# A change to a kernel

A Trainium2 kernel in raw Bass. Each change is traced through the code before it is run; then its result is given, and at the end why.

## The inputs

From the reference program:

~~~python
D_MODEL = 1024
BATCH = 1
SEQ = 512
DEPTH = 2
N_META = 16
N_EVEN = (DEPTH + 1) // 2
N_ODD = DEPTH // 2
LRU_WIDTH = D_MODEL // 2
LRU_HEADS = 4
LRU_HEAD_DIM = LRU_WIDTH // LRU_HEADS
CONV_WIDTH = 4
LRU_C = 8.0
MLA_HEADS = 8
MLA_NOPE = 64
MLA_ROPE = 32
MLA_V = 64
MLA_Q_RANK = D_MODEL // 4
MLA_KV_RANK = D_MODEL // 8
ATTN_BLOCK = 128
EVEN_IN = 2 * LRU_WIDTH + MLA_Q_RANK + MLA_KV_RANK + MLA_ROPE
EVEN_MIX = LRU_WIDTH + MLA_HEADS * MLA_V
RET_HEADS = 4
RET_QK_DIM = D_MODEL // RET_HEADS
RET_V_DIM = 2 * RET_QK_DIM
RET_CHUNK = 128
RET_IN = 2 * RET_HEADS * RET_QK_DIM + 2 * RET_HEADS * RET_V_DIM
RET_MIX = RET_HEADS * RET_V_DIM
D_FF = 4 * D_MODEL
ROPE_BASE = 10000.0
DN_ALPHA = (2 * DEPTH) ** 0.25
DN_BETA = (8 * DEPTH) ** -0.25
EPS = 1e-5
NEG_INF = -1e30
N_MIXERS = 2
N_CONV_LAYERS = (DEPTH + N_MIXERS - 1) // N_MIXERS
N_ATTN_LAYERS = DEPTH // N_MIXERS
CONV_WIDTH_2 = 3
N_HEADS = 16
KV_LATENT = 128
N_IDX_HEADS = 8
IDX_DIM = 64
TOPK_MAX = 256
def setup_inputs(seed=0):
    out = dict(first_inputs(seed))
    for name, value in second_inputs(seed + 1).items():
        if name != "x":
            out[name + "_2"] = value
    return out
def setup_inputs(seed=0):
    import zlib
    import numpy as np
    out = dict(_drawn_inputs(seed))
    spreads = {}
    factors = {'ev_b_rg_a': 8.0,
     'ev_b_rg_x': 8.0,
     'ev_q_norm_g': 8.0,
     'ev_kv_norm_g': 8.0,
     'kv_norm_g_2': 8.0,
     'kidx_ln_g_2': 8.0,
     'kidx_ln_b_2': 8.0,
     'router_bg_2': 8.0,
     'router_be_2': 7.974}
    for name, (base, spread) in spreads.items():
        noise = np.random.default_rng([zlib.crc32(name.encode()), seed]).standard_normal(out[name].shape)
        drawn = base * np.exp(spread * noise) if base else spread * noise
        out[name] = __import__('jax').numpy.asarray(drawn.astype(out[name].dtype))
    for name, factor in factors.items():
        out[name] = (out[name] * factor).astype(out[name].dtype)
    return out
~~~

## The kernel

This version passes the check below. Parts that the changes do not touch are left out, as marked.

~~~python
import math
from contextlib import ExitStack, nullcontext
import numpy as np
import concourse.bass as bass
from concourse import mybir
F = mybir.dt.float32
FR = mybir.dt.float32r
U = mybir.dt.uint32
I = mybir.dt.int32
ALU = mybir.AluOpType
ACT = mybir.ActivationFunctionType
AX = mybir.AxisListType.X
# ... lines 13 to 19 left out
ARC = 17664
SPARE = 4112
TT = [(0, 128), (128, 128), (256, 128), (384, 128), (512, 16)]
# ... lines 23 to 35 left out
        self.at = {}
    def mark(self, *keys, by=1):
        self.n += by
        for k in keys:
            self.at[k] = self.n
        return self.sem, by
    def land(self, *keys):
        return self.mark(*keys, by=16)
# ... lines 44 to 61 left out
class Engine:
# ... lines 63 to 67 left out
    def wait_ge(self, sem, n):
        if not self.real or self.seen.get(sem.name, 0) >= n:
            return
        assert n > 0, sem.name
        self.e.wait_ge(sem, n)
        self.seen[sem.name] = n
# ... lines 74 to 95 left out
    def mset(self, o, v):
        return self.e.memset(o, v)
# ... lines 98 to 103 left out
    def dma(self, o, i):
        return self.e.dma_start(o, i)
# ... lines 106 to 125 left out
def program(nc, A, out):
    ctx = ExitStack()
    with ctx:
        def sb(name, shape, dt=F):
            return ctx.enter_context(nc.sbuf_tensor("sb_" + name, shape, dt))
        def signal(name):
            return Signal(ctx.enter_context(nc.semaphore("s_" + name)))
# ... lines 133 to 147 left out
        RT = place("ret", ARC + SPARE, F, 8448)
        RTR = place("ret_r", ARC + SPARE, FR, 8448)
# ... lines 150 to 198 left out
        Xd = nc.dram_tensor("x_rows", (512, 1024), F, kind="Internal").ap()
        Yd = nc.dram_tensor("y_rows", (1024, 1024), F, kind="Internal").ap()
        Bd = nc.dram_tensor("bias_rows", (16, 640), F, kind="Internal").ap()
        ident_in, const_in, vrow_in, rope_in, gate_in, grow_in = (
# ... lines 203 to 210 stand in the diff
        tb_in = [signal(f"tb{i}_in") for i in range(4)]
        y_in = [signal(f"y{i}_in") for i in range(4)]
        y0_in = [signal(f"ya{i}_in") for i in range(4)]
        xg_in = [signal(f"xg{i}_in") for i in range(NG)]
        yy_out = [signal(f"yy{i}_out") for i in range(3)]
        lse_in = [signal(f"lse{i}_in") for i in range(2)]
        ovw_in, ovx_in, ovy_out = ([signal(f"{n}{l}") for l in range(2)] for n in ("ovw_in", "ovx_in", "ovy_out"))
        summed, turned, gated, normed, scored, weighed, ranked, upped, downed = (
            signal("pe_" + n) for n in
            ("summed", "turned", "gated", "normed", "scored", "weighed", "ranked", "upped", "downed"))
        act_emptied, dve_emptied = signal("act_emptied"), signal("dve_emptied")
        w_hi, w_lo, x_hi, x_lo = (signal(n) for n in ("w_hi", "w_lo", "x_hi", "x_lo"))
        dve_init, dve_lru, dve_ln, dve_soft, dve_rot, dve_ret, dve_rows, dve_dsa, dve_route, dve_moe = (
            signal("dve_" + n) for n in
            ("init", "lru", "ln", "soft", "rot", "ret", "rows", "dsa", "route", "moe"))
        act_lru, act_ln, act_soft, act_ret, act_rows, act_dsa, act_moe = (
            signal("act_" + n) for n in ("lru", "ln", "soft", "ret", "rows", "dsa", "moe"))
        pool_lru, pool_ln, pool_rot, pool_rows, pool_moe = (
            signal("pool_" + n) for n in ("lru", "ln", "rot", "rows", "moe"))
        ov_pe, ov_act, ov_dve, ov_pool = ([signal(f"ov_{n}{l}") for l in range(2)] for n in ("pe", "act", "dve", "pool"))
# ... lines 231 to 237 stand in the diff
        U_ = {}
        def emptied(e, key):
            if key in act_emptied:
                e.wait_ge(*act_emptied[key])
# ... lines 242 to 301 left out
        def load(e, n):
# ... lines 303 to 309 left out
            for s in srcs:
                c = s.shape[2]
                e.dma(v[:, :, at:at + c], s).then_inc(*slot_in[n % NSLOT].land(n))
# ... lines 313 to 326 left out
        def split_hi(e):
            p = e.part
            if p == len(PARTS):
                return
            e.part += 1
            e.wait_ge(*loaded(PARTS[p][0]))
            if p >= NWS:
                e.wait_ge(*summed["part", p - NWS])
            e.acp(halves_of(p)[0], part_view(p)).then_inc(*w_hi.mark(p))
        def split_lo(e):
            p = e.part
            if p == len(PARTS):
                return
            e.part += 1
            hi, lo = halves_of(p)
            e.wait_ge(*w_hi[p])
            e.tt(lo, part_view(p), hi.bitcast(F), ALU.subtract).then_inc(*w_lo.mark(p))
# ... lines 344 to 407 left out
        ar.at = 13740
        rb, onehot, lut = ar.take(16)[0:32], ar.take(2, 320)[0:32], ar.take(2, 320)[0:16]
        def start_sp(e):
            e.dma(ident, A["c_mats"][:, 0:128]).then_inc(*ident_in.land("all"))
            X = A["x"][0]
            e.dma(xt[0:16, 0, :], A["meta_tokens"]).then_inc(*x_in[0].land())
            e.dma(xt[16:128, 0, :], X[0:112, :]).then_inc(*x_in[0].land("all"))
            for i in range(1, 4):
                e.dma(xt[:, i, :], X[128 * i - 16:128 * i + 112, :]).then_inc(*x_in[i].land("all"))
            e.dma(xt[0:16, 4, :], X[496:512, :]).then_inc(*x_in[4].land("all"))
            for n in range(2):
                load(e, n)
            e.dma(cst[:, 128:768], A["c_mats"][:, 128:768]).then_inc(*const_in.land())
            e.dma(cst[:, 768:1024], A["c_onesn"]).then_inc(*const_in.land("all"))
            e.dma(rb, A["rel_bias_2"]).then_inc(*lut_in.land())
            e.dma(onehot, A["c_onehot"].rearrange("p (a b) -> p a b", a=2)).then_inc(*lut_in.land("all"))
# ... lines 424 to 437 left out
        def tables_pe(e, side):
# ... lines 439 to 442 left out
            e.wait_ge(*lut_in["all"])
# ... lines 444 to 446 left out
        def start_act(e):
            e.wait_ge(*dve_init["vrow"])
            r = 0
            for name, n in VROWS:
# ... lines 451 to 456 left out
                e.dma(vrow[r:r + n, :], src).then_inc(*vrow_in.land("all"))
# ... lines 458 to 474 left out
        def start_dve(e):
            e.mset(vrow[:, :], 0.0).then_inc(*dve_init.mark("vrow"))
            e.mset(eps5, 1e-5).then_inc(*dve_init.mark())
            e.mset(eps6, 1e-6).then_inc(*dve_init.mark("eps"))
            e.mset(tmpA[:, :, :], 0.0).then_inc(*dve_init.mark("tmp"))
            for f in range(8):
# ... lines 481 to 488 left out
                e.tt(HS[:, 1, f, :], hT[:, f, :], HS[:, 0, f, :].bitcast(F), ALU.subtract).then_inc(*x_lo.mark(("x", f)))
# ... lines 490 to 495 left out
        def start_pool(e):
# ... lines 497 to 499 left out
            for i, name in enumerate(GROWS[2:4]):
                e.dma(sm[:, 320 + 8 * i:328 + 8 * i], A[name][0].rearrange("(p o) -> p o", o=8)).then_inc(*grow_in.land())
# ... lines 502 to 506 left out
            e.dma(Bd.rearrange("h (a b) -> h a b", a=2), lut).then_inc(*lut_out.land("all"))
# ... lines 508 to 527 left out
        def gates_pe(e, side, c):
            e.wait_ge(*gate_in["all"])
            e.wait_ge(*dve_lru["conv", c])
            for g, vv in (("r", va), ("i", vx)):
# ... lines 532 to 534 left out
                t.then_inc(*gated.mark((g, c)))
        def rms_pe(e, side, what):
# ... lines 537 to 542 left out
            t.then_inc(*normed.mark(("rms", what)))
# ... lines 544 to 570 left out
        def gates_act(e, c):
            for g, dst, name in (("r", RG, "ev_b_rg_a"), ("i", IG, "ev_b_rg_x")):
                e.wait_ge(*gated[g, c])
# ... lines 574 to 581 left out
        def rms_act(e, what):
            _, n, _, root = RMS[what]
            e.wait_ge(*normed["rms", what])
            e.act(halves(root), whole(U_["rms", what], T1), ACT.Sqrt, scale=1.0 / n, bias=eps5).then_inc(
                *act_emptied.mark(("rms", what)))
        def even_act(e):
# ... lines 588 to 592 left out
            for m in range(4, 11):
# ... lines 594 to 600 left out
                if m == 9:
                    e.wait_ge(*lut_out["all"])
# ... lines 603 to 687 left out
        def even_pool(e):
            e.wait_ge(*turned["vt"])
            e.dma(C96[0:96, :], A["c_rope96"][0]).then_inc(*rope_in.land())
# ... lines 691 to 710 left out
        ar.at = 0
        KT = ar.take(8, T1)
        ar.at = base0
# ... lines 714 to 716 left out
        ar.at = base0 + 8 * T1
# ... lines 718 to 767 left out
        def mla_pe(e, units):
# ... lines 769 to 780 left out
            for step, x in mla_order():
# ... lines 782 to 850 left out
                if step == "o":
# ... lines 852 to 861 left out
                    for j in ((0,), (1, 4), (2, 3))[c]:
                        q0, jn = 128 * j, TT[j][1]
# ... lines 864 to 872 left out
        def mla_act(e):
            for step, x in mla_order():
# ... lines 875 to 909 left out
                if step == "l":
# ... lines 911 to 915 left out
                    for i in range(4):
                        h = 4 * x + i
                        e.dma(QH[96:97, h, :], LROW[i:i + 1, x, :]).then_inc(
                            *lse_in[x].land(*(range(4 * x, 4 * x + 4) if i == 3 else [])))
                if step == "t":
# ... lines 921 to 923 left out
                    if h >= 2:
                        e.wait_ge(*weighed["mla", 3 * h - 4])
# ... lines 926 to 934 left out
                if step == "e":
                    e.wait_ge(*weighed["mla", 6 * x + 5])
                    e.acp(halves(HS[:, 0, 4 + x, :]), whole(U_["o", x], T1)).then_inc(*x_hi.mark(("mix0", 4 + x)))
        def mla_dve(e):
            e.mset(sm[:, 100:260], 1.0).then_inc(*dve_soft.mark())
            e.wait_ge(*dve_soft.now)
            for step, x in mla_order():
                if step == "mix":
                    e.wait_ge(*x_hi["mix0", x])
                    e.tt(HS[:, 1, x, :], XC[:, x, :], HS[:, 0, x, :].bitcast(F), ALU.subtract).then_inc(
# ... lines 945 to 952 left out
                if step == "rot":
                    e.wait_ge(*dve_emptied["qturn", x])
                    e.wait_ge(*pool_rot["q", x])
                    e.tt(QH[0:96, x, :], QH[0:96, x, :], rots[x % 2], ALU.add).then_inc(*dve_soft.mark(("q", x)))
                if step == "s":
                    these = blocks_of(step, x)
                    e.wait_ge(*scored["mla", these[-1]])
# ... lines 960 to 976 left out
                if step == "t":
                    u = U_["t", x]
                    e.wait_ge(*scored["t", x])
# ... lines 980 to 987 left out
                if step == "e":
                    hi, lo = HS[:, 0, 4 + x, :], HS[:, 1, 4 + x, :]
                    e.wait_ge(*x_hi["mix0", 4 + x])
                    e.tt(halves(lo), whole(U_["o", x], T1), halves(hi).bitcast(F), ALU.subtract).then_inc(
                        *dve_emptied.mark(("o", x)))
        def more_rows_pool(e, g):
            k = KT[96:128, 4 * g:4 * g + 4, :]
            e.mset(k, 0.0).then_inc(*pool_rot.mark())
            e.wait_ge(*pool_rot.now)
            e.mset(k[0:1], 1.0).then_inc(*pool_rot.mark(("krows", g)))
            e.wait_ge(*pool_rot["krows", g])
        def mla_pool(e):
            for step, x in mla_order():
                if step == "turn":
                    e.wait_ge(*turned["qturn", x])
                    e.tt(QH[0:96, x, :], QH[0:96, x, :], C96[0:96, :], ALU.mult).then_inc(*pool_rot.mark(("q", x)))
                    if x == 1:
                        e.wait_ge(*pool_rot["q", 1])
# ... lines 1006 to 1073 left out
        def raw_dve(e, l, m):
# ... lines 1075 to 1077 left out
            if ks:
                o, v = raw_vectors(l, 1, ks)
                e.tt(o, v, raw_vectors(l, 0, ks)[0].bitcast(F), ALU.subtract).then_inc(
                    *x_lo.mark(("raw vectors", l, ks[0])))
            e.stt(raw_of(l, 1, m)[:, 0:T], of_norm(hT[:, m, :], l), vec(g + "_g", 8 * c + m),
                  raw_of(l, 0, m)[:, 0:T].bitcast(F), ALU.mult, ALU.subtract).then_inc(*x_lo.mark(("raw", l, m)))
# ... lines 1084 to 1099 left out
        def normed_act(e, key, at, o, fn, signal, mark):
            e.wait_ge(*dve_ln["z", key])
            e.act(o, o, fn, scale=-1.0, bias=raw_vector_of(at)[1]).then_inc(*signal.mark(mark))
# ... lines 1103 to 1123 left out
        def ln_stats_pe(e, l):
# ... lines 1125 to 1135 left out
            t.then_inc(*normed.mark(("mean", l)))
        def ln_root_pe(e, uc, l):
# ... lines 1138 to 1145 left out
            t.then_inc(*normed.mark(("rs", l)))
        def ln_hooks(e, units, l):
            return {2: lambda: ln_stats_pe(e, l), 4: lambda: ln_root_pe(e, units.take(e, ("rs", l)), l)}
        def ln_act(e, l, vectors, finish):
# ... lines 1150 to 1155 left out
            for x, what in zip(mean_rows(l), ("mean", "rs")):
                e.wait_ge(*normed[what, l])
# ... lines 1158 to 1178 left out
        def ln_dve(e, l, finish):
# ... lines 1180 to 1185 left out
            e.wait_ge(*normed["mean", l])
# ... lines 1187 to 1209 left out
            def lower(m):
                e.wait_ge(*x_hi["ln", l, m])
                e.stt(of_norm(HS[:, 1, m, :], l), of_norm(hT[:, m, :], l), vec(g + "_b", 8 * c + m),
                      of_norm(HS[:, 0, m, :], l).bitcast(F), ALU.add, ALU.subtract).then_inc(*x_lo.mark(("ln", l, m)))
# ... lines 1214 to 1307 left out
        def mlp_dve(e, l):
            T = span(2 * l)[1]
            for hf in range(2):
                for m in ups(hf):
# ... lines 1312 to 1317 left out
                    e.tt(BR[:, 1, i, 0:T], x, BR[:, 0, i, 0:T].bitcast(F), ALU.subtract).then_inc(
                        *x_lo.mark(("ff", l, hf, i)))
                for m in range(8):
                    out_splits(e, split_lo, m)
# ... lines 1322 to 1334 left out
        def out0_act(e):
            for m in range(8):
                split_hi(e)
# ... lines 1338 to 1340 left out
        def out0_dve(e):
            for m in range(8):
                split_lo(e)
# ... lines 1344 to 1350 left out
        def rows_of_ret(x, at, a, b):
            return x[:, at:at + a * b].rearrange("p (a b) -> p a b", a=a)
        YR = rows_of_ret(RT, 0, 16, T2)
        VTH, VTL = (rows_of_ret(RTR, at, 5, 512) for at in (8192, 10752))
        ST_AT = (0, 512, 912, 1184, 1328)
# ... lines 1356 to 1361 stand in the diff
        def upper_of_qk(i):
            return QH_[:, i, :] if i < 2 else KH_[:, i - 2, :]
        def qk_part(x, i):
            return late(x[:, i, :]) if i < 2 else x[:, i, :]
        vT = tmpA[:, 0:4, :]
# ... lines 1367 to 1375 left out
        def qk_copy(m):
            x, u = qk[:, qk_row(m), :], U_["od", m]
# ... lines 1378 to 1382 left out
        def ret_norm_pe(e, units, h):
            u = units.take(e, ("rms", h))
            e.wait_ge(*dve_ret["sq", h])
            e.mm(u[:, 0:T2], ones, late(ta0), True, True).then_inc(*normed.mark(("ret", h)))
        def ret_turn_pe(e, units, h, i):
            t0, tn = TT[i]
            u = units.take(e, ("vt", h, i))
            for f in range(4):
                emptied(e, ("od", 16 + 4 * h + f))
                t = e.tp(u[0:tn, 128 * f:128 * f + 128], vT[:, f, t0:t0 + tn], ident)
            t.then_inc(*turned.mark(("vt", h, i)))
        def ret_scores_pe(e, units, h, j):
            j0, jn = TT[j]
# ... lines 1396 to 1398 left out
            for k in range(2):
                o, kh, kl = u[0:jn, 0:T1 - a], KH_[:, k, j0:j0 + jn], QKL[:, 2 + k, j0:j0 + jn]
# ... lines 1401 to 1403 left out
            t.then_inc(*scored.mark(("ret", h, j)))
        def ret_pe(e, units):
            for h in range(4):
                q_cols, k_cols = ([c] for c in qk_cols(h))
                if h == 0:
                    dense_all(e, "od", q_cols, 8, raw_x(1, 16), T2, units, True, ln_hooks(e, units, 1), raw=True)
                    dense_all(e, "od", k_cols, 8, raw_x(1), T1, units, False, raw=True)
                else:
                    dense_all(e, "od", q_cols, 8, late_x(1), T2, units, False)
                    for n, m in enumerate(dense(e, "od", k_cols, 8, ln_x(1), T1, units, False)):
                        if n == 0:
                            ret_norm_pe(e, units, h - 1)
                dense_all(e, "od", vg_cols(h)[:2], 8, ln_x(1), T1, units, False)
                for n, m in enumerate(dense(e, "od", vg_cols(h)[2:], 8, late_x(1), T2, units, False)):
                    for i in ((0, 1, 2), (3, 4), (), ())[n]:
                        ret_turn_pe(e, units, h, i)
                    for j in ((), (0,), (1, 2, 3, 4), ())[n]:
                        ret_scores_pe(e, units, h, j)
                for f in range(4):
# ... lines 1423 to 1430 stand in the diff
                        e.mm(u[:, a - 16:T2], vh, ph, j == 0, False)
                        e.mm(u[:, a - 16:T2], vh, pl, False, False)
                        t = e.mm(u[:, a - 16:T2], vl, ph, False, j == 4)
                    t.then_inc(*weighed.mark(("ret", h, f)))
            outs = Ring(BANK, U_, emptied)
# ... lines 1436 to 1446 left out
        def mix1_of(k, half):
            return (HS, YS)[k // 8][:, half, k % 8, :]
# ... lines 1449 to 1456 left out
        def ret_scaled_act(e, h):
            e.wait_ge(*normed["ret", h])
            e.act(late(ta0), U_["rms", h][:, 0:T2], ACT.Sqrt, scale=1.0 / 512, bias=eps5).then_inc(
                *act_emptied.mark(("rms", h)))
        def ret_first(n):
            m = (0, 1, 8, 9)[n]
            return ("od", m), qk_half(qk[:, qk_row(m), :], m // 8), T2 if m < 8 else T1
# ... lines 1464 to 1472 left out
        def ret_act(e):
            def late_hi(ks):
                for k in ks:
                    e.wait_ge(*pool_rot["y", k // 4, k % 4])
                    e.acp(late(mix1_of(k, 0)), YR[:, k, :]).then_inc(*x_hi.mark(("mix1", k)))
            for h in range(4):
                for n, m in enumerate(tiles(qk_cols(h))):
                    if h > 0 or n >= 3:
                        split_hi(e)
# ... lines 1482 to 1484 left out
                    if h > 0 and m % 2:
                        e.wait_ge(*summed["od", m])
                        e.acp(*qk_copy(m)).then_inc(*act_emptied.mark(("od", m)))
                    if h > 0 and n == 0:
                        ret_squares_act(e, h - 1)
                    if h > 0 and n == 2:
                        ret_scaled_act(e, h - 1)
                split_hi(e)
                if h > 0:
# ... lines 1494 to 1500 stand in the diff
                        e.act(YR[:, m - 32, :], U_["od", m][:, 0:T2], ACT.Silu).then_inc(
                            *act_emptied.mark(("od", m)))
                    elif m % 2:
                        e.acp(halves(vT[:, m % 4, :]), whole(U_["od", m], T1)).then_inc(*act_emptied.mark(("od", m)))
                    if h == 0:
                        biased_act(e, 1, n)
                    for i in ((), (0, 1), (2, 3))[n] if n < 3 else ():
                        e.wait_ge(*dve_rot["rope", h, 2 * (i // 2)])
                        e.acp(upper_of_qk(i), qk_part(qk, i)).then_inc(*act_ret.mark(("upper", h, i)))
# ... lines 1510 to 1516 stand in the diff
                if h == 3:
                    late_hi(range(8))
                for f in range(4):
                    e.wait_ge(*weighed["ret", h, f])
# ... lines 1521 to 1523 left out
            split_hi(e)
            ret_scaled_act(e, 3)
            split_hi(e)
            late_hi(range(12, 13))
            split_hi(e)
            late_hi(range(13, 16))
            for m in range(8):
                two_first_splits(e, split_hi, m, 1)
# ... lines 1532 to 1548 left out
        def ret_dve(e):
            def late_lo(ks):
                for k in ks:
                    e.wait_ge(*x_hi["mix1", k])
                    e.tt(late(mix1_of(k, 1)), YR[:, k, :], late(mix1_of(k, 0)).bitcast(F), ALU.subtract).then_inc(
                        *x_lo.mark(("mix1", k)))
            for h in range(4):
                for n, m in enumerate(tiles(qk_cols(h))):
                    if h > 0 or n >= 3:
                        split_lo(e)
                    if h == 0 and n >= 2:
                        ret_first_dve(e, n)
                    if h > 0 and m % 2 == 0:
                        e.wait_ge(*summed["od", m])
                        e.cp(*qk_copy(m)).then_inc(*dve_emptied.mark(("od", m)))
# ... lines 1564 to 1568 left out
                split_lo(e)
                if h > 0:
                    for f in range(4):
                        e.wait_ge(*pool_rot["y", h - 1, f])
                e.wait_ge(*rot_in["all"])
                for z in (0, 2):
                    x1, x2, s, t0, t1 = (qk_half(x, z) for x in (qk[:, z, :], qk[:, z + 1, :], sR, ta0, ta1))
                    m = (2 * h if z == 0 else 8 + 2 * h)
                    emptied(e, ("od", m))
                    if z == 2:
                        e.wait_ge(*dve_rot["rope", h, 0])
# ... lines 1580 to 1585 stand in the diff
                    e.wait_ge(*pool_rot["x2", h, z])
                    e.tt(x2, x2, t0, ALU.add).then_inc(*dve_rot.mark(("rope", h, z)))
# ... lines 1588 to 1594 stand in the diff
                        e.cp(halves(vT[:, m % 4, :]), whole(U_["od", m], T1)).then_inc(*dve_emptied.mark(("od", m)))
                    for i in ((0, 1), (2, 3))[n - 2] if n in (2, 3) else ():
                        e.wait_ge(*act_ret["upper", h, i])
                        e.tt(qk_part(QKL, i), qk_part(qk, i), upper_of_qk(i).bitcast(F), ALU.subtract).then_inc(
                            *dve_rot.mark(("lower", h, i)))
                    for i in ((0, 1, 2), (3, 4), (), ())[n - 4] if n >= 4 else ():
                        tn = TT[i][1]
                        e.wait_ge(*act_ret["vt", h, i])
                        e.tt(VTL[0:tn, i, :], U_["vt", h, i][0:tn, 0:512], VTH[0:tn, i, :].bitcast(F),
                             ALU.subtract).then_inc(*dve_emptied.mark(("vt", h, i)))
                    js = ((), (0,), (1, 2, 3, 4), ())[n - 4] if n >= 4 else ()
                    for j in js:
                        j0, jn = TT[j]
                        a = max(j0, 16)
                        e.wait_ge(*scored["ret", h, j])
                        e.wait_ge(*decay_in[h])
                        e.stt(ret_weights(RT, 1, j), U_["s", h, j][0:jn, 0:T1 - a], 1.0 / 16.0, Dt[0:jn, a - j0:T1 - j0],
                              ALU.mult, ALU.mult).then_inc(*dve_emptied.mark(("s", h, j)))
                    for j in js:
                        e.wait_ge(*act_ret["p", h, j])
                        e.tt(ret_weights(RTR, 1, j), ret_weights(RT, 1, j), ret_weights(RTR, 0, j).bitcast(F),
# ... lines 1616 to 1619 left out
            split_lo(e)
            ret_root_dve(e, 3)
            split_lo(e)
            ret_scaled_dve(e, 3)
            late_lo(range(12, 13))
            split_lo(e)
            late_lo(range(13, 16))
            for m in range(8):
                two_first_splits(e, split_lo, m, 1)
# ... lines 1629 to 1634 left out
        def ret_pool(e):
            e.wait_ge(*summed[("w2", 0, 1), 7])
            e.dma(cR, A["c_ropeR"][0]).then_inc(*rot_in.land())
            e.dma(sR, A["c_ropeR"][1]).then_inc(*rot_in.land("all"))
            for h in range(4):
                if h > 0:
                    e.wait_ge(*dve_emptied["s", h - 1, 4])
                e.dma(Dt, A["c_decay"][h]).then_inc(*decay_in.land(h))
                if h > 0:
                    ret_scaled_pool(e, h - 1)
                e.wait_ge(*rot_in["all"])
                for z in (0, 2):
                    for i in range(2):
# ... lines 1648 to 1653 stand in the diff
            for f in range(4):
                y = YR[:, 4 * h + f, :]
                e.wait_ge(*dve_ret["o", h, f])
                e.wait_ge(*act_emptied["od", 32 + 4 * h + f])
                e.tt(y, y, late(vT[:, f, :]), ALU.mult).then_inc(*pool_rot.mark(("y", h, f)))
        ar = Arena()
        X = ar.take(4, 1024)
# ... lines 1661 to 1669 left out
        def rows_tile(m):
            return [X[:, :, 512 * h + 64 * m:512 * h + 64 * m + 64].rearrange("p t (a o) -> p t a o", o=4) for h in range(2)]
# ... lines 1672 to 1749 left out
        def bn(e, t, i):
            e.e.bn_stats(stats(t)[0][:, 6 * i:6 * i + 6], grid(X[:, t, 128 * i:128 * i + 1], (512, 2), (1, 128))).then_inc(*dve_rows.mark())
# ... lines 1752 to 1765 left out
        def centre_dve(e, t, key):
# ... lines 1767 to 1769 left out
            e.ts(X[:, t, :], X[:, t, :], mv[:, 0:1], rs, ALU.subtract, ALU.mult).then_inc(
                *dve_rows.mark(("centred", key, t)))
        def centre_act(e, t, key):
            st, mv, rs = stats(t)
            if t == 1:
                e.wait_ge(*dve_rows["shift", key, t])
                e.wait_ge(*turned["x", key, t, 7])
                e.act(X[:, t, :], X[:, t, :], ACT.Identity, scale=rs, bias=mv[:, 0:1]).then_inc(
                    *act_rows.mark(("centred", key, t)))
        def centred(key, t):
            return act_rows["centred", key, t] if t == 1 and key[1] == 0 else dve_rows["centred", key, t]
        def turn_pe(e, units, key):
            us = [units.take(e, ("bank", key, i)) for i in range(4)]
            for t in range(4):
                e.wait_ge(*centred(key, t))
# ... lines 1785 to 1806 left out
        def turn_dve(e, key, parts):
# ... lines 1808 to 1813 left out
            if parts:
                for f in range(8):
                    e.wait_ge(*x_hi["rows", f])
                    e.tt(HS[:, 1, f, 16:T1], xT(f), HS[:, 0, f, 16:T1].bitcast(F), ALU.subtract).then_inc(
                        *x_lo.mark(("rows", f)))
        def gb_rows(e, l):
            e.wait_ge(*wused(l, PLACES))
            for i in range(2):
                e.dma(GB[0:1, i, :], A[GROWS[i]][l:l + 1, :]).then_inc(*gb_in.land(l))
        def gb_pe(e, units, l):
            e.wait_ge(*gb_in[l])
# ... lines 1825 to 1899 left out
        def router_means_pe(e, l):
            e.wait_ge(*dve_route["sums", l])
            e.mm(router_means(), onesn, router_sums(), True, True).then_inc(*ranked.mark(("means", l)))
        def router_centre_dve(e, l):
            w, u = router_view(l), router_means()
            e.wait_ge(*ranked["means", l])
            e.cp(router_shift(), u[:, 72:144]).then_inc(*dve_route.mark(("shift sums", l)))
            e.tt(w, w, grid(u[:, 0:72], (0, 8), (1, 72)), ALU.subtract).then_inc(*dve_route.mark(("router", l)))
        def router_shift_dve(e, l):
            e.wait_ge(*bias_in[l])
# ... lines 1910 to 1912 left out
        def finish_sp(e, l):
            bb = bias_row()
            e.wait_ge(*summed[("proj", l), 0])
            e.dma(bb[:, 0:8], spread(A["router_bg_2"], 8 * l, 8)).then_inc(*bias_in.land())
            e.dma(bb[:, 8:72], spread(A["router_be_2"], 64 * l, 64)).then_inc(*bias_in.land(l))
        ar.at = base
# ... lines 1919 to 1945 left out
        def conv_act(e):
# ... lines 1947 to 1963 left out
            for t in range(4):
                e.wait_ge(*turned["rows", t, 1])
                e.act(dealt(X[:, t, :])[:, 64:128], in_order(U_["rows", t, 1][:, 0:512]), ACT.Identity, scale=ALPHA).then_inc(*act_emptied.mark(("rows", t, 1)))
            proj_act(e, 0, 8)
            finish_act(e, 0)
        def conv_dve(e):
            for m in CMS:
# ... lines 1971 to 1993 left out
                if m < 8:
# ... lines 1995 to 1998 left out
                    e.tt(YS[:, 1, m, 0:512], v, YS[:, 0, m, 0:512].bitcast(F), ALU.subtract).then_inc(
                        *x_lo.mark(("conv", m)))
            for t in range(4):
                e.wait_ge(*turned["rows", t, 0])
                e.ts(dealt(X[:, t, :])[:, 0:64], in_order(U_["rows", t, 0][:, 0:512]), ALPHA, None, ALU.mult).then_inc(*dve_emptied.mark(("rows", t, 0)))
            proj_dve(e, 0, 8)
            finish_dve(e, 0)
        def conv_pool(e):
            e.wait_ge(*summed[("w2", 1, 1), 7])
            e.mset(ub[:, :, 0:2], 0.0).then_inc(*pool_rows.mark("pad"))
        ar.at = base - 2048
# ... lines 2010 to 2044 left out
        def dsa_pe(e, units):
# ... lines 2046 to 2061 left out
            for i in range(1, 4):
# ... lines 2063 to 2065 left out
                for h in range(8):
                    p = 64 * (h % 2)
                    u = units.take(e, ("idx", i, h))
                    e.mm(u[:, 0:n], qi[p:p + 64, h // 2, 128 * i:128 * i + 128], kT[p:p + 64, 0:n], True,
                         True).then_inc(*scored.mark(("idx", i, h)))
# ... lines 2071 to 2075 left out
            for x in range(-5, 64):
# ... lines 2077 to 2091 left out
                if x >= 0:
# ... lines 2093 to 2099 left out
                    q.then_inc(*weighed.mark(("dsa", x)))
# ... lines 2101 to 2114 left out
        def dsa_act(e):
# ... lines 2116 to 2137 left out
            for i in range(1, 4):
                n = 128 * (i + 1)
                for h in range(8):
                    y = 8 * i + h
                    e.wait_ge(*scored["idx", i, h])
# ... lines 2143 to 2147 left out
            for x in range(-3, 64):
# ... lines 2149 to 2156 left out
                if 0 <= x + 1 < 64:
                    n = 128 * ((x + 1) % 4 + 1)
                    e.wait_ge(*turned["dp", x + 1])
                    if x + 1 >= 2:
                        e.wait_ge(*weighed["dsa", x - 1])
                    e.acp(PTd[:, (x + 1) % 2, 0:n], U_["dp", x + 1][:, 0:n]).then_inc(*act_emptied.mark(("dp", x + 1)))
                if x >= 0 and x % 4 == 3:
                    e.wait_ge(*weighed["dsa", x])
# ... lines 2165 to 2173 left out
        def dsa_dve(e):
            for t in range(4):
# ... lines 2176 to 2180 left out
                e.wait_ge(*norm_in["g"])
# ... lines 2182 to 2236 left out
            for x in range(-3, 64):
                if x in (0, 1):
                    split_lo(e)
                if x + 3 < 64:
# ... lines 2241 to 2244 left out
                    e.wait_ge(*scored["dsa", x + 3])
# ... lines 2246 to 2260 left out
            for k in range(16):
                e.wait_ge(*x_hi["dsa", k])
                H_ = (HS, YS)[k // 8]
                e.tt(H_[:, 1, k % 8, 0:512], oT[k], H_[:, 0, k % 8, 0:512].bitcast(F), ALU.subtract).then_inc(
# ... lines 2265 to 2267 left out
        def dsa_pool(e):
            for h in range(16):
                i = h % 4
                src = bass.AP(Bd.tensor, 640 * h, [[1, 128], [1, 512]])
                e.wait_ge(*lut_out["all"])
# ... lines 2273 to 2275 left out
                e.dma(TB[:, i, :], src).then_inc(*tb_in[i].land(h))
        def late_gb(e):
            e.wait_ge(*x_lo["dsa", 15])
            e.dma(GB2[:, 0, :], spread(A["ln2_g_2"], 0, 1024)).then_inc(*late_in.land())
            e.dma(GB2[:, 1, :], spread(A["ln2_b_2"], 0, 1024)).then_inc(*late_in.land("all"))
        def dsa_sp(e):
            e.wait_ge(*dve_rows["y1", (0, 1), 3])
            e.dma(G3[:, 0:128], spread(A["kv_norm_g_2"], 0, 128)).then_inc(*norm_in.land())
            e.dma(G3[:, 128:192], spread(A["kidx_ln_g_2"], 0, 64)).then_inc(*norm_in.land())
            e.dma(G3[:, 192:256], spread(A["kidx_ln_b_2"], 0, 64)).then_inc(*norm_in.land("g"))
        ar.at = base
# ... lines 2287 to 2292 left out
        ar.at = base
# ... lines 2294 to 2296 left out
        at = [0]
# ... lines 2298 to 2371 left out
        def moe_load(e, l, n):
# ... lines 2373 to 2380 left out
            elif i in (17, 18):
                e.wait_ge(*(wused(0, last_in(0, i)) if l == 1 else weighed["ret", 3, 3]))
# ... lines 2383 to 2394 left out
            e.dma(dst, src).then_inc(*wsignal(l, n).land(("moe", l, n)))
# ... lines 2396 to 2412 left out
        def last_rows(e):
            e.wait_ge(*pool_rows["x", 2, 3])
            for i in range(2):
                e.dma(GB[0:1, i, :], A[GROWS[2 + i]][1:2, :]).then_inc(*last_in_rows.land("all"))
# ... lines 2417 to 2429 left out
        def route_pe(e, units, l):
# ... lines 2431 to 2448 left out
            q.then_inc(*ranked.mark(("cum", l)))
# ... lines 2450 to 2452 left out
            q.then_inc(*ranked.mark(("idx", l)))
# ... lines 2454 to 2492 left out
        def moe_pe(e, units, l):
            route_pe(e, units, l)
            for x in range(-1, 65):
# ... lines 2496 to 2503 left out
                if 0 <= x < 64:
# ... lines 2505 to 2511 left out
                    a.then_inc(*upped.mark(("w1", l, x)))
                    b.then_inc(*upped.mark((l, x)))
                if x == 12:
                    gb_pe(e, units, l)
                if x == 3:
                    u = units.take(e, ("more idx", l))
                    index_mm(e, u, 16, Bk, [dve_route["more onehot", l]] * 2).then_inc(*ranked.mark(("more idx", l)))
                if x >= 1:
# ... lines 2520 to 2522 left out
                    e.wait_ge(*act_emptied["hT", l, d])
                    a, b = down_mm(e, units, ("y", l, d), hhT[:, d % 2], wplace(l, n).rearrange("p (o n) -> p o n", o=2))
                    a.then_inc(*downed.mark(("left", l, d)))
                    b.then_inc(*downed.mark((l, d)))
# ... lines 2527 to 2532 stand in the diff
            for c in range(8):
                e.wait_ge(*(dve_route["first", l, c] if c < 4 else dve_route["second", l]))
                e.act(EA[:, 64 * c:64 * c + 64], E_[:, 64 * c:64 * c + 64], ACT.Identity, scale=aid[:, c:c + 1]).then_inc(
                    *act_moe.mark(("ea", l)))
# ... lines 2537 to 2540 left out
            for x in range(-1, 65):
                if x >= 1:
                    d = x - 1
                    e.wait_ge(*turned["hT", l, d])
                    if d >= 2:
                        e.wait_ge(*downed[l, d - 2])
                    e.acp(hhT[:, d % 2], halves(U_["hT", l, d][:, 0:2 * CAP])).then_inc(*act_emptied.mark(("hT", l, d)))
                if 0 <= x < 64:
                    e.wait_ge(*upped["w1", l, x])
# ... lines 2550 to 2555 left out
                if x == 26:
                    for t in range(4):
                        e.wait_ge(*pool_rows["x", 2 * l, 3])
                        e.act(X[:, t, :], X[:, t, :], ACT.Identity, scale=ALPHA).then_inc(*act_moe.mark(("alpha", l)))
                if x >= 1:
                    d = x - 1
                    e.wait_ge(*downed["left", l, d])
# ... lines 2563 to 2571 left out
        def route_dve(e, l):
# ... lines 2573 to 2623 left out
            e.wait_ge(*ranked["cum", l])
# ... lines 2625 to 2637 left out
            e.wait_ge(*ranked["idx", l])
# ... lines 2639 to 2706 left out
        def moe_dve(e, l):
            e.wait_ge(*grow_in["all"])
            route_dve(e, l)
            for x in range(-1, 65):
                n = x + 1
                if n < 64:
                    e.wait_ge(*turned["xgT", l, n])
                    if n >= 2:
                        e.wait_ge(*upped[l, n - 2])
                    columns_dve(e, l, dve_moe, xgT[:, n % 2], U_["xgT", l, n]).then_inc(*dve_emptied.mark(("xgT", l, n)))
                if 0 <= x < 64:
                    d = hs[CAP:2 * CAP, x % 2, :]
                    e.wait_ge(*act_emptied["up", l, x])
                    e.wait_ge(*upped[l, x])
# ... lines 2721 to 2724 left out
                if x == 3:
                    e.wait_ge(*ranked["more idx", l])
# ... lines 2727 to 2730 left out
                if x >= 1:
                    d = x - 1
                    e.wait_ge(*downed[l, d])
# ... lines 2734 to 2738 left out
            e.mset(sm[:, 242:243], 0.0).then_inc(*dve_moe.mark(("end", l)))
        def gather(e, dst, b):
            return e.e.indirect_dma_start(dst, None, Xh, bass.IndirectOffsetOnAxis(ap=ig[:, b:b + 1], axis=0),
                                          bounds_check=1023, oob_is_err=False)
        def scatter(e, src, b):
            return e.e.indirect_dma_start(Yh, bass.IndirectOffsetOnAxis(ap=isc[:, b:b + 1], axis=0), src, None,
                                          bounds_check=2047, oob_is_err=False)
# ... lines 2746 to 2758 stand in the diff
            if l == 1:
                e.wait_ge(*dve_rows["scaled", 7])
            e.mset(xg[:, :, :], 0.0).then_inc(*pool_moe.mark())
# ... lines 2762 to 2767 stand in the diff
            for x in range(-1, 65):
                n = x + 1
                if n + NG < 64 and n < 64:
                    e.wait_ge(*turned["xgT", l, n])
                    gather(e, xg[:, n % NG, :], n + NG).then_inc(*xg_in[n % NG].land((l, n + NG)))
# ... lines 2773 to 2781 left out
            e.mset(sm[:, 241:242], 0.0).then_inc(*pool_moe.mark(("end", l)))
        def over_run(e, l, block):
# ... lines 2784 to 2786 left out
            with e.e.If(n > 0):
                e.wait_ge(*downed[l, 63])
# ... lines 2789 to 2799 left out
        def over_sp(e, l, j):
# ... lines 2801 to 2803 left out
            for c in range(3):
                W = EW[l][c][bass.ds(x, 1), :, :] if e.real else EW[l][c][0:1, :, :]
                i = e.dma(ovw[:, c, :], W.rearrange("a (p o) n -> (a p) (o n)", o=2 if c == 2 else 8))
# ... lines 2807 to 2841 left out
        def over_pool(e, l, j):
# ... lines 2843 to 2847 left out
            e.mset(sm[:, 240:241], 0.0).then_inc(*ov_pool[l].mark(("end", j)))
            e.wait_ge(*ov_pool[l]["end", j])
        def combine_act(e, l):
# ... lines 2851 to 2855 left out
            for t in range(4 if l else 3):
# ... lines 2857 to 2860 left out
                e.act(copy, X[:, t, :], ACT.Identity, scale=-1.0 / 1024, acc=less).then_inc(*act_rows.mark())
                e.wait_ge(*act_rows.now)
                e.act(copy, X[:, t, :], ACT.Square, bias=less, acc=var).then_inc(*act_rows.mark())
# ... lines 2864 to 2867 left out
        def combine_dve(e, l, last):
# ... lines 2869 to 2881 left out
            def close(t):
# ... lines 2883 to 2895 left out
                else:
                    e.ts(x, x, mv[:, 0:1], rs, op, ALU.mult).then_inc(*dve_rows.mark(("centred", key, t)))
# ... lines 2898 to 2915 left out
        def combine_sp(e, l):
            e.wait_ge(*pool_moe["end", l])
            e.wait_ge(*dve_moe["end", l])
            e.wait_ge(*downed[l, 63])
            for d in (61, 62, 63):
                e.wait_ge(*yy_out[d % 3][l, d])
            for t in range(4):
                e.dma(YL[t][0], Yd[128 * t:128 * t + 128, :]).then_inc(*y0_in[t].land(l))
                e.dma(YL[t][1], Yd[512 + 128 * t:640 + 128 * t, :]).then_inc(*y_in[t].land(l))
# ... lines 2925 to 2983 left out
        def sync(e):
# ... lines 2985 to 3003 left out
            for t in range(4):
                e.wait_ge(*dve_rows["out", t])
                e.dma(out[0, 128 * t:128 * t + 128, :], YL[t][0]).then_inc(*out_done.land("all"))
            e.wait_ge(*out_done["all"])
# ... lines 3008 to 3088 left out
~~~

## The check

Each version is built for the chip and then run in the instruction-level simulator with its race detector on. The run must end, and the outputs must be finite and agree with the reference within bounds. A version can fail by a data race, a semaphore race, a deadlock, NaN or inf, wrong values, a read of memory that it has not written, or a refusal by the build. The simulator fills memory that was never written with NaN and refuses most reads of bytes that still belong to an earlier tile.

## Change 1, to the kernel above

~~~diff
--- before.py
+++ after.py
@@ -203,8 +203,8 @@
             signal(n + "_in") for n in ("ident", "const", "vrow", "rope", "gate", "grow"))
         x_in = [signal(f"x{i}_in") for i in range(5)]
         late_in, last_in_rows = signal("late_in"), signal("last_in")
-        rot_in, decay_in, gb_in, bias_in, norm_in, rows_out, lut_in, lut_out, out_done = (
-            signal(n) for n in ("rot_in", "decay_in", "gb_in", "bias_in", "norm_in", "rows_out", "lut_in", "lut_out",
+        rot_in, decay_in, gb_in, bias_in, norm_in, rows_out, act_rows_out, lut_in, lut_out, out_done = (
+            signal(n) for n in ("rot_in", "decay_in", "gb_in", "bias_in", "norm_in", "rows_out", "act_rows_out", "lut_in", "lut_out",
                                "out_done"))
         slot_in = [signal(f"slot{i}_in") for i in range(NSLOT)]
         more_in = [signal(f"more{i}_in") for i in range(15)]
@@ -231,7 +231,7 @@
         every = [x for s in (slot_in, more_in, tb_in, y0_in, y_in, xg_in, yy_out, lse_in, x_in, ovw_in, ovx_in, ovy_out,
                              ov_pe, ov_act, ov_dve, ov_pool) for x in s]
         every += [late_in, last_in_rows, ident_in, const_in, vrow_in, rope_in, gate_in, grow_in, rot_in, decay_in, gb_in, bias_in, norm_in,
-                  rows_out, lut_in, lut_out, out_done, summed, turned, gated, normed, scored, weighed, ranked, upped, downed,
+                  rows_out, act_rows_out, lut_in, lut_out, out_done, summed, turned, gated, normed, scored, weighed, ranked, upped, downed,
                   act_emptied, dve_emptied, w_hi, w_lo, x_hi, x_lo, dve_init, dve_lru, dve_ln, dve_soft,
                   dve_rot, dve_ret, dve_rows, dve_dsa, dve_route, dve_moe, act_lru, act_ln, act_soft, act_ret, act_rows,
                   act_dsa, act_moe, pool_lru, pool_ln, pool_rot, pool_rows, pool_moe]
@@ -1356,6 +1356,8 @@
         Dt, cR, sR = (RT[:, at:at + T1] for at in (16000, 16528, 17056))
         qk, QKL = (rows_of_ret(x, 17584, 4, T1) for x in (RT, RTR))
         QH_, KH_ = rows_of_ret(RTR, 19696, 2, T2), rows_of_ret(RTR, 20720, 2, T1)
+        def last_weights(x, half):
+            return x[:, 13312 + 1344 * half + ST_AT[4]:13312 + 1344 * half + ST_AT[4] + 16]
         def ret_weights(x, half, j):
             n, at = T1 - max(TT[j][0], 16), 13312 + 1344 * half + ST_AT[j]
             return x[0:TT[j][1], at:at + n]
@@ -1423,8 +1425,8 @@
                     u = units.take(e, ("o", h, f))
                     for j, (j0, jn) in enumerate(TT):
                         a = max(j0, 16)
-                        vh, vl = (x[0:jn, j, 128 * f:128 * f + 128] for x in (VTH, VTL))
-                        ph, pl = (ret_weights(RTR, half, j) for half in range(2))
+                        vh, vl = (x[:, j, 128 * f:128 * f + 128] for x in (VTH, VTL))
+                        ph, pl = (last_weights(RTR, half) if j == 4 else ret_weights(RTR, half, j) for half in range(2))
                         if f == 0:
                             emptied(e, ("vt", h, j))
                             e.wait_ge(*dve_ret["p", h, j])
@@ -1494,7 +1496,7 @@
                     for f in range(4):
                         e.wait_ge(*pool_rot["y", h - 1, f])
                 for n, m in enumerate(tiles(vg_cols(h))):
-                    if n > 0 and (h > 0 or n < 7):
+                    if n > 0 and (h > 0 or n < 4):
                         split_hi(e)
                     e.wait_ge(*summed["od", m])
                     if m >= 32:
@@ -1510,7 +1512,11 @@
                     for i in ((0, 1, 2), (3, 4), (), ())[n - 4] if n >= 4 else ():
                         tn = TT[i][1]
                         e.wait_ge(*turned["vt", h, i])
+                        if i == 4:
+                            e.wait_ge(*pool_rot["zeros"])
                         e.acp(VTH[0:tn, i, :], U_["vt", h, i][0:tn, 0:512]).then_inc(*act_ret.mark(("vt", h, i)))
+                    if h == 0 and 4 <= n < 7:
+                        split_hi(e)
                     for j in ((), (0,), (1, 2, 3, 4), ())[n - 4] if n >= 4 else ():
                         e.wait_ge(*dve_emptied["s", h, j])
                         e.acp(ret_weights(RTR, 0, j), ret_weights(RT, 1, j)).then_inc(*act_ret.mark(("p", h, j)))
@@ -1580,6 +1586,8 @@
                     e.tt(t0, x1, s, ALU.mult).then_inc(*dve_rot.mark(("x1", h, z)))
                     emptied(e, ("od", m + 1))
                     e.tt(t1, x2, s, ALU.mult).then_inc(*dve_rot.mark(("x2", h, z)))
+                    if h == 0 and z == 2:
+                        split_lo(e)
                     e.wait_ge(*dve_rot["x2", h, z])
                     e.wait_ge(*pool_rot["x1", h, z])
                     e.tt(x1, x1, t1, ALU.subtract).then_inc(*dve_rot.mark())
@@ -1588,7 +1596,7 @@
                     if h > 0 and z == 0:
                         split_lo(e)
                 for n, m in enumerate(tiles(vg_cols(h))):
-                    if n > 1 if h > 0 else 0 < n < 7:
+                    if n > 1 if h > 0 else 1 < n < 7:
                         split_lo(e)
                     if m < 32 and m % 2 == 0:
                         e.wait_ge(*summed["od", m])
@@ -1648,6 +1656,12 @@
                         x, c = qk_half(qk[:, z + i, :], z), qk_half(cR, z)
                         e.wait_ge(*dve_rot[f"x{i + 1}", h, z])
                         e.tt(x, x, c, ALU.mult).then_inc(*pool_rot.mark((f"x{i + 1}", h, z)))
+                if h == 0:
+                    e.wait_ge(*summed["od", 9])
+                    for at in (8192 + 2048, 10752 + 2048):
+                        e.mset(RT[:, at:at + 512], 0.0).then_inc(*pool_rot.mark())
+                    for half in range(2):
+                        e.mset(last_weights(RT, half), 0.0).then_inc(*pool_rot.mark("zeros"))
             ret_scaled_pool(e, 3)
             sums_pool(e, ("out", 1), 2)
         def ret_scaled_pool(e, h):
@@ -2527,6 +2541,9 @@
             units.drain(e)
             over_run(e, l, over_pe)
         def moe_act(e, l):
+            for t in (1, 2):
+                e.wait_ge(*centred((l, 0), t))
+                e.dma(Xd[128 * t:128 * t + 128, :], X[:, t, :]).then_inc(*act_rows_out.land(l))
             for h in range(2):
                 e.wait_ge(*summed["logits", l, h])
                 e.acp(logits_half(h), U_["logits", l, h][0:72, 0:256]).then_inc(*act_emptied.mark(("logits", l, h)))
@@ -2746,13 +2763,14 @@
         def rows_pool(e, l, t):
             x = dealt(X[:, t, :])
             e.wait_ge(*rows_out[l])
+            e.wait_ge(*act_rows_out[l])
             e.wait_ge(*act_emptied["gb", l, 1])
             e.wait_ge(*turned["x", (l, 0), t, 7])
             e.tt(x, x, in_order(GB[:, 0, :]), ALU.mult).then_inc(*pool_rows.mark())
             e.wait_ge(*pool_rows.now)
             e.tt(x, x, in_order(GB[:, 1, :]), ALU.add).then_inc(*pool_rows.mark(("x", 2 * l, t)))
         def moe_pool(e, l):
-            for t in range(4):
+            for t in (0, 3):
                 e.wait_ge(*centred((l, 0), t))
                 e.dma(Xd[128 * t:128 * t + 128, :], X[:, t, :]).then_inc(*rows_out.land(l))
             e.wait_ge(*summed[("proj", l), 7])
@@ -2762,6 +2780,7 @@
             e.wait_ge(*pool_moe.now)
             e.wait_ge(*dve_route["ig", l])
             e.wait_ge(*rows_out[l])
+            e.wait_ge(*act_rows_out[l])
             for b in range(NG):
                 gather(e, xg[:, b, :], b).then_inc(*xg_in[b].land((l, b)))
             e.wait_ge(*dve_emptied["idx", l])
~~~

### Trace

1. The hunks.
- Hunks 1 and 2: new signal `act_rows_out`, declared and added to `every`.
- Hunk 3: `last_weights(x, half)`, 128 partitions by 16 columns at `13312 + 1344 * half + ST_AT[4]`.
- Hunk 4, `ret_pe`: `vh`, `vl` take all 128 partitions of `VTH`, `VTL`; for j = 4, `ph`, `pl` come from `last_weights(RTR, half)`.
- Hunks 5 and 6, `ret_act`: at h = 0 three `split_hi` calls (n = 4, 5, 6) move from the top of the trip to after the `vt` copies; a wait on `pool_rot["zeros"]` before the i = 4 copy.
- Hunks 7 and 8, `ret_dve`: at h = 0 one `split_lo` moves from n = 1 of the vg loop into the z = 2 rotation.
- Hunk 9, `ret_pool`: at h = 0, a wait on `summed["od", 9]` and four memsets through `RT`.
- Hunks 10 to 13: stores of `X[:, 1]`, `X[:, 2]` into `Xd` move to ScalarE; `rows_pool` and the gathers wait on `act_rows_out[l]`.

2. Shapes. T1 is 528 (`Dt, cR, sR` step by 528) and T2 is 512 (`YR` holds 16 rows below 8192). For j = 0 to 3, jn = 128, so `x[:, j, ...]` equals the old slice. For j = 4: a = 512, the output is `u[:, 496:512]`, and `ret_weights` has n = 528 − 512 = 16 at 13312 + 1328 = 14640 (half 0) and 15984 (half 1). `last_weights` names the same columns, 14640..14656 and 15984..16000, ending exactly where `Dt` begins. Both operands now span 128 partitions, with 16 moving columns against 16 output columns. The shapes agree.

3. Who writes the new rows? Partitions 16..127 of `VTH[:, 4]` (8192 + 4·512 = 10240..10752), `VTL[:, 4]` (12800..13312) and both `last_weights`. The memsets cover `RT[:, 10240:10752]`, `RT[:, 12800:13312]` and both weight pieces on all 128 partitions: every newly read byte. Later heads write only `[0:tn]` and `[0:jn]` with 16 rows, so the zeros last through h = 3 and add 0·0 to the sum. A float32 SBUF memset on GpSimd touches no PSUM. The memsets write under the name `RT` and TensorE reads under `RTR`; `place` is left out, so how the two names are tied together is not visible.

4. Memsets against earlier users of those bytes. A guard is `e.wait_ge(*summed["od", 9])`, the second k column of head 0, together with the `dve_rot` waits above it. The earlier tenant of that arena range lies in lines left out. The `raw_x` operands of the first two `dense_all` calls are finished on TensorE by `("od", 9)`, since the Trainium skill, "TensorE: Matmul & The Clock Gate", states that matmuls start and end in program order.

5. Memsets against ScalarE's and TensorE's accesses. Let `pool_rot` stand at p after `("x2", 0, 2)`. The memsets mark p+1, p+2, p+3, p+4, and `"zeros"` is marked twice, so it ends at p+4 by `self.at[k] = self.n`. The four ranges are disjoint, and only Pool increments this signal.
- `VTH[0:16, 4]`: ScalarE writes it at n = 5 behind `e.wait_ge(*pool_rot["zeros"])`. Closed by that line.
- `VTL[0:16, 4]`: VectorE writes it behind `act_ret["vt", 0, 4]`, marked by the copy that follows that wait.
- Half 0, j = 4: ScalarE's `acp(ret_weights(RTR, 0, 4), ...)` comes at n = 6, later on the engine that already waited.
- TensorE's reads at j = 4 follow `emptied(e, ("vt", h, 4))` and `dve_ret["p", h, 4]`, both downstream of the zeros.

6. Half 1, j = 4, columns 15984..16000: does VectorE's `stt` into `ret_weights(RT, 1, 4)` race the last memset? It is issued at n = 6 and waits only on `scored["ret", 0, 4]` and `decay_in[0]`. But at n = 5 VectorE runs `e.wait_ge(*act_ret["vt", 0, 4])` before the `VTL` subtraction for i = 4, and the `stt` stands later in the same stream. The chain is memset (p+4), ScalarE wait, copy, `act_ret`, VectorE wait, `stt`. That wait closes it.

7. Split counts. ScalarE, h = 0, vg loop of 8 trips: before, n = 1..6 gave 6; now n = 1..3 plus n = 4..6 give 6. VectorE, h = 0: before, n = 1..6 gave 6; now one at z = 2 plus n = 2..6 give 6. Part numbers after the loop are unchanged.

8. Does the earlier `split_lo` stall for ever? Let s be the part index on entry to `ret_act` and `ret_dve`. At h = 0 the qk loop splits once (n = 3: part s), then once after it (s+1). The moved `split_lo` takes s+2 and waits on `w_hi[s+2]`. ScalarE issues that split at the top of vg trip n = 1. Before it, ScalarE needs `summed["od", 16]` (trip 0), whose part was split earlier, and `biased_act(e, 1, 0)`, which is left out. Trip 0 holds no `rope` wait; those come at n = 1 (`rope, 0, 0`) and n = 2 (`rope, 0, 2`), after the split. `split_hi` also waits on `summed["part", s+2 − NWS]`. TensorE could be held there by a PSUM unit that VectorE empties only in its vg loop (m = 16). With m = 16 and 17 the only new units before that point and a ring whose size is left out, the printed lines show no cycle. Pool's `x1`, `x2` products for z = 2 need only `dve_rot` marks issued before the moved call.

9. Do the delayed `split_hi` calls starve TensorE? Trips 4, 5, 6 take parts s+5, s+6, s+7 as before. Trip 4 now first waits `summed["od", m]` for the first gate tile and `turned["vt", 0, 0..2]`, which TensorE issues right after that tile. From h = 1 on, the split at the top of trip n precedes the wait for tile n by several parts, as only six splits serve eight trips and the last ones feed later columns. VectorE's `split_lo` at the top of its n = 4 waits `w_hi[s+5]`; ScalarE reaches it after the turns, which need `emptied("od", 16..19)`, done by VectorE at n = 0 and 2. At n = 5 ScalarE's split precedes its wait on `dve_emptied["s", 0, 0]`, so VectorE's `split_lo` at n = 5 is released before it must produce the scores; n = 6 is alike. The turns (3, 4) and `scored` j = 0 come from TensorE after the second gate tile, whose part is already split. The mapping of parts to tiles is left out.

10. The new wait at n = 5 on `"zeros"`: Pool needs `summed["od", 9]` and the z = 2 products, all long past by then. The inserted marks raise later `pool_rot` values by 4, and all waits on those later values go by key.

11. The row stores. `act_rows_out.land(l)` runs twice per layer: 16, 32 for l = 0 and 48, 64 for l = 1; `rows_out` likewise, down from four landings. Each wait asks for the full count, 32 or 64, which the Trainium skill, "DMA: Bandwidth & Descriptors", gives as the only value meaning that all data has landed. Could layer 1's stores fill layer 0's count? They wait on `centred((1, 0), t)`, downstream of `pool_rows["x", 0, t]`, marked after Pool passed the 32 wait. Each semaphore has one issuing queue.

12. `centred((l, 0), 1)` is `act_rows`, ScalarE's own mark, and the wait before the DMA gives completion; t = 2 waits on `dve_rows`. `rows_pool` overwrites `X[:, t]` behind both store signals, and ScalarE's scaling at x == 26 follows `pool_rows["x", 2 * l, 3]`. The gathers wait on both signals. Layer 1's writes to `Xd` follow the centring, which depends on layer 0's gathered results. A plain float32 copy is legal from ScalarE's queue.

13. Weighing. No printed line shows an unordered pair or a cycle. The riskiest new access is the last memset against VectorE's `stt` on columns 15984..16000, closed by `e.wait_ge(*act_ret["vt", h, i])` at i = 4 behind `pool_rot["zeros"]`. Doubt remains over the earlier tenant of the zeroed range, the `RT`/`RTR` naming and the moved splits, all decided in unprinted lines. The forecast is a pass.

Verdict before the run: it passes the check (chance of passing: 66 in 100).

### Result

The version read memory that it had not written, or went out of bounds.

~~~text
RuntimeError: Attempt to read data for sbuf tensor sb_ret_r_59 (id: 19) accessed memory that's potentially conflicting with
  - sb_ret_58 (line 138, 
~~~

## Trying a fix

The message refuses a read made through `sb_ret_r_59` (id 19), the float32r tensor `RTR`, because the bytes conflict with `sb_ret_58`, the float32 tensor `RT`. Line 138 belongs to `sb_ret_58`; the rest is cut, reader and address included.
Both tensors share one place, and the last name written owns the bytes. Hunk 9 writes 10240..10752, 12800..13312, 14640..14656 and 15984..16000 through `RT` on 128 partitions. Later `RTR` writes cover only 16 partitions at j = 4. Hunk 4 then makes TensorE read all 128 through `RTR`, so partitions 16 to 127 still belong to `RT`.
All four pieces need a float32r write. ScalarE already waits for `"zeros"` and already copies float32 into float32r, so it can rewrite them before the first `VTH` copy at i = 4.

~~~diff
--- before.py
+++ after.py
@@ -1515,4 +1515,10 @@
                         if i == 4:
                             e.wait_ge(*pool_rot["zeros"])
+                            if h == 0:
+                                for at in (8192 + 2048, 10752 + 2048):
+                                    e.acp(RTR[:, at:at + 512], RT[:, at:at + 512]).then_inc(*act_ret.mark())
+                                for half in range(2):
+                                    e.acp(last_weights(RTR, half), last_weights(RT, half)).then_inc(*act_ret.mark())
+                                e.wait_ge(*act_ret.now)
                         e.acp(VTH[0:tn, i, :], U_["vt", h, i][0:tn, 0:512]).then_inc(*act_ret.mark(("vt", h, i)))
                     if h == 0 and 4 <= n < 7:
~~~

The four copies give every zeroed byte to `RTR` before the partial writes. The `act_ret.now` wait orders them before the `VTH` copy, and VectorE's wait on `act_ret["vt", 0, 4]` counts them before its `VTL` and weight writes. Reading `RT` and writing `RTR` on the same bytes is already done by the weight subtraction. The four extra marks shift later keyed counts consistently. The remaining risk is a second fault in the moved splits or the earlier tenant, so a pass is likely but not certain. Chance of passing: 84 in 100.

The patched version passed the check.

The run confirms the ownership fault; it was not run on a chip. "All four pieces need a float32r write" is too strict: the message names tensors, not dtypes. The patch only quiets the check: the copies put the same zeros back on the same bytes. It keeps the whole change, but adds four ScalarE copies and a wait at h = 0. The memsets in `ret_pool` are the other place to mend. One place for both tensors is inferred, as `place` is not printed.

## Why change 1 failed

The simulator refuses most reads of bytes last written under another tensor; the rule comes from the check. The kernel before the change also mixed the names, but its matmuls read only `[0:jn]` rows, each written under `RTR` first, as in `e.tt(ret_weights(RTR, 1, j), ...)`. By the equal size and last arguments to `place`, both names likely address the same zeroed bytes behind the `pool_rot["zeros"]` chain, so only the checker objects (chip not run).

The trace in hindsight. Step 3 went wrong. It saw the mismatch and dropped it: "The memsets write under the name `RT` and TensorE reads under `RTR`; `place` is left out, so how the two names are tied together is not visible." It assumed that covering the bytes was enough. The printed lines `place("ret", ...)` and `place("ret_r", ...)` give two names with different dtypes and equal size and last arguments, which points to one offset, and the check states that most reads of bytes that still belong to an earlier tile are refused. The printed code also shows the discipline: VectorE writes `ret_weights(RT, 1, j)`, then rewrites it as `ret_weights(RTR, 1, j)` before TensorE reads it.

Step 13 listed "the `RT`/`RTR` naming" among the points decided in unprinted lines and forecast a pass. The column arithmetic of steps 2 and 3 recounts correctly. The ordering in steps 5 and 6 stands, and the patched version keeps those waits.

Step 9's claim about which parts feed which tiles was not supported by printed lines, and its count is wrong for the heads it names: six splits serve the eight trips at h = 0 only, while from h = 1 on ScalarE splits at n = 1 to 7, seven times. Step 9 also credits VectorE with emptying all of tiles 16 to 19; by the printed `m % 2` tests VectorE empties the even ones and ScalarE the odd ones. Step 1 also miscounts the hunks: the diff has twelve, so the row stores are hunks 10 to 12. None of these slips bears on the failure.

To carry over. When a change widens a read over memory that is placed under two tensor names, check that every newly read partition was last written under the name the reader uses, padding memsets included.
